# A change to a kernel

A Trainium2 kernel in raw Bass. Each change is traced through the code before it is run; then its result is given, and at the end why.

## The inputs

From the reference program:

~~~python
D_MODEL = 1024
BATCH = 1
SEQ = 1024
DEPTH = 2
N_META = 16
N_A_LAYERS = DEPTH // 2
N_B_LAYERS = DEPTH - N_A_LAYERS
SSM_GROUP = 16
SSM_GROUPS = D_MODEL // SSM_GROUP
SSM_STATE = 64
DT_MIN = 1e-3
DT_MAX = 1e-1
HEAD_DIM = 64
N_Q_HEADS = D_MODEL // HEAD_DIM
N_KV_HEADS = 4
GQA_GROUP = N_Q_HEADS // N_KV_HEADS
KV_DIM = N_KV_HEADS * HEAD_DIM
WINDOW = 128
BLOCK = 128
PAD_FRONT = BLOCK - N_META
NEG = -1e30
N_EXPERT_GROUPS = 4
EXPERTS_PER_GROUP = 8
N_EXPERTS = N_EXPERT_GROUPS * EXPERTS_PER_GROUP
TOP_K = 2
D_EXPERT = D_MODEL // 2
MOE_BLOCK = 128
RMS_EPS = 1e-6
kernel_name = 'yoco_s5_swa_sink_hier_moe'
F32 = jnp.float32
_drawn_inputs = setup_inputs
def setup_inputs(seed: int = 0) -> dict:
    key = jax.random.key(seed)
    ks = iter(jax.random.split(key, 40))
    nrm = lambda shape, s: jax.random.normal(next(ks), shape, F32) * s
    G, P, C = SSM_GROUPS, SSM_STATE, SSM_GROUP
    a_im0 = jnp.pi * jnp.arange(P, dtype=F32)
    return {
        'x': nrm((BATCH, SEQ, D_MODEL), 1.0),
        'meta_tokens': nrm((N_META, D_MODEL), 1.0),
        'norm_mix': 1.0 + nrm((DEPTH, D_MODEL), 0.02),
        'norm_ffn': 1.0 + nrm((DEPTH, D_MODEL), 0.02),
        'norm_kv': 1.0 + nrm((D_MODEL,), 0.02),
        'norm_final': 1.0 + nrm((D_MODEL,), 0.02),
        'ssm_a_re': -0.5 * jnp.exp(nrm((N_A_LAYERS, G, P), 0.05)),
        'ssm_a_im': a_im0 + nrm((N_A_LAYERS, G, P), 0.01),
        'ssm_log_dt': jax.random.uniform(next(ks), (N_A_LAYERS, G), F32,
                                         minval=math.log(DT_MIN), maxval=math.log(DT_MAX)),
        'ssm_b_re': nrm((N_A_LAYERS, G, P, C), (2 * C) ** -0.5),
        'ssm_b_im': nrm((N_A_LAYERS, G, P, C), (2 * C) ** -0.5),
        'ssm_c_re': nrm((N_A_LAYERS, G, C, P), P ** -0.5),
        'ssm_c_im': nrm((N_A_LAYERS, G, C, P), P ** -0.5),
        'ssm_d': nrm((N_A_LAYERS, D_MODEL), 1.0),
        'ssm_w_glu': nrm((N_A_LAYERS, D_MODEL, 2 * D_MODEL), D_MODEL ** -0.5),
        'w_kv': nrm((D_MODEL, 2 * KV_DIM), D_MODEL ** -0.5),
        'b_kv': nrm((2 * KV_DIM,), 0.01),
        'w_q': nrm((N_B_LAYERS, D_MODEL, D_MODEL), D_MODEL ** -0.5),
        'b_q': nrm((N_B_LAYERS, D_MODEL), 0.01),
        'attn_sinks': nrm((N_B_LAYERS, N_Q_HEADS), 1.0),
        'w_o': nrm((N_B_LAYERS, D_MODEL, D_MODEL), D_MODEL ** -0.5),
        'b_o': nrm((N_B_LAYERS, D_MODEL), 0.01),
        'moe_w_grp': nrm((DEPTH, D_MODEL, N_EXPERT_GROUPS), D_MODEL ** -0.5),
        'moe_b_grp': nrm((DEPTH, N_EXPERT_GROUPS), 0.01),
        'moe_w_exp': nrm((DEPTH, D_MODEL, N_EXPERTS), D_MODEL ** -0.5),
        'moe_b_exp': nrm((DEPTH, N_EXPERTS), 0.01),
        'moe_w_gate': nrm((DEPTH, N_EXPERTS, D_MODEL, D_EXPERT), D_MODEL ** -0.5),
        'moe_w_up': nrm((DEPTH, N_EXPERTS, D_MODEL, D_EXPERT), D_MODEL ** -0.5),
        'moe_w_down': nrm((DEPTH, N_EXPERTS, D_EXPERT, D_MODEL), D_EXPERT ** -0.5),
    }
def setup_inputs(seed=0):
    import zlib
    import numpy as np
    out = dict(_drawn_inputs(seed))
    spreads = {}
    factors = {'norm_kv': 3.253,
     'norm_final': 7.325,
     'ssm_a_re': 39.04,
     'b_q': 6.917,
     'attn_sinks': 5.462,
     'b_kv': 6.367,
     'b_o': 5.643}
    for name, (base, spread) in spreads.items():
        noise = np.random.default_rng([zlib.crc32(name.encode()), seed]).standard_normal(out[name].shape)
        drawn = base * np.exp(spread * noise) if base else spread * noise
        out[name] = __import__('jax').numpy.asarray(drawn.astype(out[name].dtype))
    for name, factor in factors.items():
        out[name] = (out[name] * factor).astype(out[name].dtype)
    return out
~~~

## The kernel

This version passes the check below. Parts that the changes do not touch are left out, as marked.

~~~python
import math
from contextlib import ExitStack
import numpy as np
import concourse.bass as bass
from concourse import mybir
F32 = mybir.dt.float32
F32R = mybir.dt.float32r
I32 = mybir.dt.int32
U32 = mybir.dt.uint32
ALU = mybir.AluOpType
ACT = mybir.ActivationFunctionType
AX = mybir.AxisListType
D = 1024
SEQ = 1024
N_META = 16
T_ALL = SEQ + N_META
P = 128
DC = D // P
XT = SEQ // P
# ... lines 20 to 22 left out
S = 64
# ... lines 24 to 35 left out
def tile_rows(i):
    return P if i < XT else N_META
def tile_chunk0(i):
    return N_META // L + i * (P // L) if i < XT else 0
# ... lines 40 to 44 left out
    def sem(name):
        sems.append(nc.alloc_semaphore(name=prefix + name))
        return sems[-1]
    ctx.callback(clear)
    return sem
def make_identity(nc, pool, ident, sem):
    nc.gpsimd.memset(ident[:], 0.0).then_inc(sem, 1)
    pool.wait_ge(sem, 1)
    nc.gpsimd.affine_select(out=ident[:], in_=ident[:], compare_op=ALU.not_equal, fill=1.0, base=0,
                            pattern=[[-1, P]], channel_multiplier=1).then_inc(sem, 1)
def phase_ssm(nc, t):
    NT = XT + 1
# ... lines 57 to 61 left out
    with ExitStack() as ctx:
        def sb(name, shape, dt=F32):
            return ctx.enter_context(nc.sbuf_tensor("ssm_" + name, shape, dt))
        sem = semaphore_source(nc, ctx, "ssm_")
        ident = sb("ident", [P, P])
# ... lines 67 to 117 left out
        ident_step, consts_set, pads_set, pool_step, dve_step = (
            sem(x) for x in ("ident_step", "consts_set", "pads_set", "pool_step", "dve_step"))
# ... lines 120 to 140 left out
        def _(sp):
# ... lines 142 to 144 left out
            sp.dma_start(gmix, t["norm_mix"][0].partition_broadcast(P)).then_inc(gmix_in, 16)
# ... lines 146 to 156 left out
            sp.dma_start(dcol[:, :], t["ssm_d"][0].rearrange("(g c) -> c g", c=C),
                         allow_slow_non_contiguous=True).then_inc(b_in, 16)
            for i in range(2, NT):
                sp.wait_ge(xn_done, i - 1)
                src = t["x"][0, i * P:(i + 1) * P, :] if i < XT else t["meta_tokens"]
# ... lines 162 to 198 left out
        def _(pool):
            nc.gpsimd.memset(mhalf[:], -0.5).then_inc(consts_set, 1)
            nc.gpsimd.memset(halfpi[:], math.pi / 2).then_inc(consts_set, 1)
            make_identity(nc, pool, ident, ident_step)
# ... lines 203 to 296 left out
        def _(dve):
            steps = [0]
            def link(ins):
                ins.then_inc(dve_step, 1)
                steps[0] += 1
                dve.wait_ge(dve_step, steps[0])
# ... lines 303 to 407 left out
            link(V.tensor_tensor(dd, ident[0:C, 0:C].unsqueeze(1).to_broadcast([C, G, C]),
# ... lines 409 to 472 left out
        def _(pe):
            T = nc.tensor
            pe.wait_ge(ident_step, 2)
            pe.wait_ge(c_in, 16 * 16)
            for part in range(2):
                for q in range(4):
                    last = T.transpose(psr[:, part, q * P:(q + 1) * P], c_raw[:, part, q, :], ident[:])
            last.then_inc(ct_done, 1)
            pe.wait_ge(aq_ready, 1)
            for q in range(4):
                last = T.transpose(psr[:, 2, q * J:(q + 1) * J], lam[:, 12 + q, :], ident[0:J, 0:J])
            last.then_inc(aq_t, 1)
            for i in range(NT):
# ... lines 486 to 489 left out
                for c in range(DC):
                    last = T.transpose(pst[:, i % 2, c * P:c * P + n], xn[0:n, i % 2, c * P:(c + 1) * P],
                                       ident[0:n, 0:n])
# ... lines 493 to 496 left out
            for j in range(J + 1):
                if j < J:
                    if j >= 2:
                        pe.wait_ge(vt_done, j - 1)
                    for q, v in enumerate((v_re, v_im)):
                        last = T.transpose(pst[:, j % 2, q * P:(q + 1) * P],
                                           v[:, j].rearrange("p k c -> p (k c)"), ident[:])
                    last.then_inc(vt_mm, 1)
                if j >= 1:
# ... lines 506 to 509 left out
                    for r in range(2):
                        for q in range(2):
                            last = T.matmul(psr[r * S:(r + 1) * S, 2 + i % 2, q * NCH:(q + 1) * NCH],
# ... lines 513 to 518 left out
            for q in range(NH):
# ... lines 520 to 522 left out
                for gi in range(4):
                    j = 4 * (q // 2) + gi
                    T.matmul(psr[0:C, q % 4, gi * P:(gi + 1) * P], bb_st[:, r, j, :],
                             (ca_re, ca_ni)[r][:, j, 0:L, :].rearrange("p k c -> p (k c)"),
                             start=True, stop=False)
                    last = T.matmul(psr[0:C, q % 4, gi * P:gi * P + C], ident[0:C, 0:C], dd[:, 2 * j + r, :],
# ... lines 529 to 532 left out
            for y in range(NY):
                if y >= 4:
                    pe.wait_ge(z_done, y - 3)
                for k, g in enumerate(y_groups(y)):
                    r, j = g % 2, g // 2
                    out = psr[:, y % 4, k * NCH:(k + 1) * NCH]
                    T.matmul(out, tm[:, g, :], uc[:, g, :], start=True, stop=False)
                    last = T.matmul(out, (ca_re, ca_ni)[r][:, j, 1:, :].rearrange("p k c -> p (k c)"),
                                    st4[:, r, j, 0:NCH], start=False, stop=True)
                last.then_inc(y_mm, 1)
def phase_glu(nc, t):
    NT = XT + 1
# ... lines 545 to 549 left out
    with ExitStack() as ctx:
        def sb(name, shape, dt=F32):
            return ctx.enter_context(nc.sbuf_tensor("glu_" + name, shape, dt))
        sem = semaphore_source(nc, ctx, "glu_")
# ... lines 554 to 567 left out
        def _(sp):
# ... lines 569 to 578 left out
            for i in range(NT):
                n = tile_rows(i)
                src = t["x"][0, i * P:(i + 1) * P, :] if i < XT else t["meta_tokens"]
# ... lines 582 to 618 left out
                    V.tensor_tensor(w_lo[:, q % 2, cs, :], w_raw[:, half].rearrange("p c v m -> p c (v m)"),
                                    w_hi[:, q % 2, cs, :].bitcast(F32), ALU.subtract).then_inc(w_lo_done, 1)
            for c in range(DC):
                dve.wait_ge(z_hi_done, c + 1)
                V.tensor_tensor(z_lo[:, c, :].rearrange("p (n s) -> p n s", s=L),
                                z_raw[:, c % 2].rearrange("p s n -> p n s"),
                                z_hi[:, c, :].bitcast(F32).rearrange("p (n s) -> p n s", s=L),
                                ALU.subtract).then_inc(z_lo_done, 1)
                if c == 1:
                    split_w(0)
            dve.wait_ge(h_in, 16 * NT)
            for q in range(NQ):
                if q + 1 < NQ:
                    split_w(q + 1)
                for i in range(NT):
                    k, n = q * NT + i, tile_rows(i)
                    dve.wait_ge(sig_done, k + 1)
                    if k >= 2:
                        dve.wait_ge(h_done, k - 1)
                    V.tensor_tensor(val[0:n, k % 2, :], acc[0:n, k % BANKS, 0:QW], sig[0:n, k % 2, :],
                                    ALU.mult).then_inc(val_done, 1)
                    dve.wait_ge(val_done, k + 1)
                    hq = h[0:n, i, q * QW:(q + 1) * QW]
                    V.tensor_tensor(hq, hq, val[0:n, k % 2, :], ALU.add).then_inc(h_done, 1)
        @block.tensor
        def _(pe):
            def products(q, i, c):
                n = tile_rows(i)
                pos = N_META + i * P if i < XT else 0
                out = acc[0:n, (q * NT + i) % BANKS, :]
                zh, zl = z_hi[:, c, pos:pos + n], z_lo[:, c, pos:pos + n]
                wh, wl = w_hi[:, q % 2, c, :], w_lo[:, q % 2, c, :]
                nc.tensor.matmul(out, zh, wh, start=(c == 0), stop=False)
                nc.tensor.matmul(out, zl, wh, start=False, stop=False)
                return nc.tensor.matmul(out, zh, wl, start=False, stop=(c == DC - 1))
            for c in range(DC):
                pe.wait_ge(z_lo_done, c + 1)
                pe.wait_ge(w_lo_done, 2 * c // DC + 1)
                for i in range(BANKS):
                    last = products(0, i, c)
                    if c == DC - 1:
                        last.then_inc(acc_done, 1)
            for q in range(NQ):
                pe.wait_ge(w_lo_done, 2 * (q + 1))
                for i in range(BANKS if q == 0 else 0, NT):
                    k = q * NT + i
                    if k >= BANKS:
                        pe.wait_ge(val_done, k - BANKS + 1)
                    for c in range(DC):
                        last = products(q, i, c)
                    last.then_inc(acc_done, 1)
# ... lines 670 to 675 stand in the diff
NO_TOKEN = 8192
def phase_moe(nc, t, layer, out=None):
    NT = XT + 1 if layer == 0 else XT
    last_layer = out is not None
    KC = DC // 2
    FW = FC // 2
    COLS = RT * N_EXP
    ROWS = SEQ + (N_META if layer == 0 else 0)
    XB = 3
    NB = 6
    h = t["h"]
    xn_dram, y_dram = t[f"xn_dram{layer}"], t[f"y_dram{layer}"]
    w_gate = t["moe_w_gate"][layer].rearrange("e (p c) f -> e p c f", c=DC)
    w_up = t["moe_w_up"][layer].rearrange("e (p c) f -> e p c f", c=DC)
    w_down = t["moe_w_down"][layer].rearrange("e (p c) d -> e p c d", c=FC)
    with ExitStack() as ctx:
        def sb(name, shape, dt=F32):
            return ctx.enter_context(nc.sbuf_tensor(f"moe{layer}_{name}", shape, dt))
        def ps(name, banks):
            return ctx.enter_context(nc.psum_tensor(f"moe{layer}_{name}", [P, banks * 512], F32))
        sem = semaphore_source(nc, ctx, f"moe{layer}_")
        ident = sb("ident", [P, P])
        ones = sb("ones", [P, P])
        tri = sb("tri", [P, P])
        mhalf = sb("mhalf", [P, 1])
        work = sb("work", [P, 6 * D])
        xn = work[:, 0:XB * D].rearrange("p (b d) -> p b d", b=XB)
        gain = work[:, 3 * D:4 * D]
# ... lines 704 to 711 stand in the diff
        gates = sb("gates", [P, 2, NT])
        w4, ohg, eg = (sb(x, [P, NT, N_GRP]) for x in ("w4", "ohg", "eg"))
        w8, sel, oh1, oh2 = (sb(x, [P, NT, E_GRP]) for x in ("w8", "sel", "oh1", "oh2"))
        big = sb("big", [P, NT, N_EXP])
        msk = sb("msk", [P, 2, NT, N_EXP])
        msum = sb("msum", [P, NT, N_EXP])
        pfx = sb("pfx", [P, NT, N_EXP])
        cum = sb("cum", [P, NT, N_EXP])
        ge = sb("ge", [P, NT, RT - 1])
        ohr = sb("ohr", [P, NT, RT])
        oh_slot = sb("oh_slot", [P, 4, P])
        iota_i = sb("iota_i", [P, COLS], I32)
        iota_p1 = sb("iota_p1", [P, 1])
        desc = sb("desc", [P, E_GRP])
        thr = sb("thr", [P, RT - 1])
        iota_r = sb("iota_r", [P, RT])
        iota_m = sb("iota_m", [P, P])
        iota_c = sb("iota_c", [P, COLS])
        code = sb("code", [P, 2, NT])
        act_f = sb("act_f", [P, COLS - N_EXP])
        act_p = sb("act_p", [P, COLS - N_EXP])
        act_o = sb("act_o", [P, COLS - N_EXP])
        ones_r = sb("ones_r", [P, COLS - N_EXP])
        over = sb("over", [P, 2])
        slot_f = sb("slot_f", [P, COLS])
        idx_out = sb("idx_out", [P, COLS], I32)
        idx_in = sb("idx_in", [P, COLS], I32)
        tile_col = sb("tile_col", [1, 2 * N_EXP], I32)
        tile_exp = sb("tile_exp", [1, 2 * N_EXP], I32)
        n_more = sb("n_more", [1, 1], I32)
        raw = sb("raw", [P, 6, KC * F])
        hi, lo = (sb(x, [P, 3, KC * F], F32R) for x in ("hi", "lo"))
        gi = sb("gi", [P, 1], I32)
        unit = sb("unit", [P, 2])
        si = sb("si", [P, 1], I32)
        xg = sb("xg", [P, D])
# ... lines 748 to 765 stand in the diff
        hi_done, lo_done, w_used = (sem(x) for x in ("hi_done", "lo_done", "w_used"))
        ix_step, xg_in, xt_mm, xt_hi, xt_lo, silu_done, hid_done, ht_mm, ht_hi, ht_lo, y_done, y_out = (
            sem(x) for x in ("ix_step", "xg_in", "xt_mm", "xt_hi", "xt_lo", "silu_done", "hid_done",
                             "ht_mm", "ht_hi", "ht_lo", "y_done", "y_out"))
        yc_in = [sem(f"yc_in{b}") for b in range(NB)]
        y_free, h_new, fin_sq, fin_rstd, fin_done, out_done = (
            sem(x) for x in ("y_free", "h_new", "fin_sq", "fin_rstd", "fin_done", "out_done"))
        yc = raw[:, :, :].rearrange("p k (c d) -> p k c d", c=2)
        EARLY = (5, 6, 7)
        def first_pieces(k):
# ... lines 776 to 781 stand in the diff
            def load(k, expert):
                if k < 4:
                    src = (w_gate, w_up)[k // 2][expert][:, KC * (k % 2):KC * (k % 2 + 1), :]
                else:
                    src = w_down[expert][:, FW * (k - 4):FW * (k - 3), :]
                sp.dma_start(raw[:, k, :].rearrange("p (c f) -> p c f", c=KC if k < 4 else FW),
                             src).then_inc(raw_in[k], 16)
            sp.dma_start(gain, t["norm_ffn"][layer].partition_broadcast(P)).then_inc(gain_in, 16)
            sp.dma_start(w_rt[:, :, 0:N_GRP],
# ... lines 791 to 798 stand in the diff
                if i < NB:
                    load(i, 0)
            for k in range(4):
                sp.wait_ge(lo_done, first_pieces(k) + 1)
                load(k, 1)
            sp.wait_ge(list_ready, 1)
            n_q = sp.value_load(n_more[0:1, 0:1], min_val=0, max_val=N_EXP) + N_EXP
            def load_of(k, tile, number):
                expert = sp.value_load(tile_exp[0:1, bass.ds(tile, 1)], min_val=0, max_val=N_EXP - 1)
                for i, kk in enumerate(k):
                    sp.wait_ge(lo_done, number + (i - NB + 1))
                    sp.wait_ge(list_ready, 1)
                    src_e = bass.ds(expert, 1)
                    if kk < 4:
                        src = (w_gate, w_up)[kk // 2][src_e][:, :, KC * (kk % 2):KC * (kk % 2 + 1), :]
                    else:
                        src = w_down[src_e][:, :, FW * (kk - 4):FW * (kk - 3), :]
                    sp.dma_start(raw[:, kk, :].rearrange("p (c f) -> p c f", c=KC if kk < 4 else FW),
                                 src.rearrange("o p c f -> (o p) c f")).then_inc(raw_in[kk], 16)
            with sp.Fori(2, n_q) as e:
                load_of(range(4), e, e * 6)
                load_of(range(4, 6), e - 1, e * 6 + 4)
            load_of(range(4, 6), n_q - 1, n_q * 6 + 4)
            if last_layer:
                sp.dma_start(gain, t["norm_final"].partition_broadcast(P)).then_inc(gain_in, 16)
            sp.wait_ge(y_free, n_q + 1)
            for i in range(NT):
                if i >= NB:
                    sp.wait_ge(h_new, 2 * (i - NB + 1))
                sp.dma_start(yc[0:rows(i), i % NB],
                             y_dram[2 * i * P:2 * (i * P + rows(i)), :].rearrange("(p k) d -> p k d", k=2)
                             ).then_inc(yc_in[i % NB], 16)
            if last_layer:
                for i in range(NT):
                    sp.wait_ge(fin_done, i + 1)
                    sp.dma_start(out[0, i * P:(i + 1) * P, :], h[:, i, :]).then_inc(out_done, 16)
                sp.wait_ge(out_done, 16 * NT)
            for b in range(XB):
                sp.wait_ge(xn_out[b], 16 * ((NT + XB - 1 - b) // XB))
        @block.gpsimd
        def _(pool):
            G_ = nc.gpsimd
            G_.memset(y[:, 0:1], 0.0).then_inc(y_free, 1)
            G_.memset(mhalf[:], -0.5).then_inc(consts_set, 1)
            make_identity(nc, pool, ident, ident_step)
            G_.memset(ones[:], 1.0).then_inc(consts_set, 1)
            G_.memset(ones_r[:], 1.0).then_inc(consts_set, 1)
            pool.wait_ge(consts_set, 2)
            G_.affine_select(out=tri[:], in_=ones[:], compare_op=ALU.is_gt, fill=0.0, base=0,
                             pattern=[[1, P]], channel_multiplier=-1).then_inc(consts_set, 1)
            n_pool = [0]
            def link(ins):
                ins.then_inc(pool_step, 1)
                n_pool[0] += 1
                pool.wait_ge(pool_step, n_pool[0])
# ... lines 854 to 869 left out
            for i in range(NT):
                pool.wait_ge(squares_done, i + 1)
                s_i, r_i = ss[0:rows(i), i:i + 1], rstd[0:rows(i), i:i + 1]
                link(G_.tensor_scalar(s_i, s_i, 1.0 / D, EPS, ALU.mult, ALU.add))
                G_.tensor_tensor(r_i, s_i, mhalf[0:rows(i), :], ALU.pow).then_inc(rstd_done, 1)
# ... lines 875 to 919 left out
        def _(act):
            A = nc.scalar
            def squares(i):
                if i:
                    act.wait_ge(squares_done, i)
                A.activation(xg[0:rows(i)], h[0:rows(i), i, :], ACT.Square,
                             accum_out=ss[0:rows(i), i:i + 1]).then_inc(squares_done, 1)
            squares(0)
            for i in range(NT):
                if i + 1 < NT:
                    squares(i + 1)
                act.wait_ge(xt_mm_r, i + 1)
                if i >= 2:
                    act.wait_ge(lg_mm, i - 1)
                n = rows(i)
                A.copy(xt_r[:, i % 2, :, 0:n],
                       ps_r[i % 2].rearrange("p (c m) -> p c m", c=DC)[:, :, 0:n]).then_inc(xt_cp_r, 1)
# ... lines 937 to 940 left out
            act.wait_ge(exp_ready, 1)
            A.activation(eg[:, :, :], eg[:, :, :], ACT.Exp).then_inc(exp_done, 1)
            act.wait_ge(exp_ready, 2)
            A.activation(col["e2"][:, :], col["e2"][:, :], ACT.Exp).then_inc(exp_done, 1)
# ... lines 945 to 955 left out
            def silu_of(e):
                act.wait_ge(w_used, 4 if isinstance(e, int) and e == 0 else e * 6 + 2)
                A.activation(silu[:, :], ps_g[:, :], ACT.Silu).then_inc(silu_done, 1)
            def hidden_hi_part(e):
                act.wait_ge(ht_mm, e + 1)
                A.copy(h_hi[:, :, :].rearrange("p c m -> p (c m)"), ps_ht[:, :]).then_inc(ht_hi, 1)
            def store_y(e, used):
                act.wait_ge(w_used, used)
                act.wait_ge(y_free, e + 1)
                A.copy(y[:, :], ps_y[:, :]).then_inc(y_done, 1)
            x_hi_part(0)
            split_hi(first_pieces(3), 3, 16)
            silu_of(0)
            x_hi_part(1)
            for k in range(3):
                split_hi(6 + k, k, 32)
            hidden_hi_part(0)
            with act.Fori(1, n_q - 1) as e:
                split_hi(e * 6 + 3, 3, e * 16 + 16)
                split_hi(e * 6 + 4, 4, e * 16)
                act.wait_ge(hid_done, e)
                silu_of(e)
                split_hi(e * 6 + 5, 5, e * 16)
                x_hi_part(e + 1)
                for k in range(3):
                    split_hi(e * 6 + 6 + k, k, e * 16 + 32)
                hidden_hi_part(e)
                store_y(e - 1, e * 6 + 6)
            split_hi(n_q * 6 - 3, 3, n_q * 16)
            split_hi(n_q * 6 - 2, 4, n_q * 16 - 16)
            act.wait_ge(hid_done, n_q - 1)
            silu_of(n_q - 1)
            split_hi(n_q * 6 - 1, 5, n_q * 16 - 16)
            for k in range(2):
                act.wait_ge(raw_in[4 + k], n_q * 16)
                act.wait_ge(w_used, n_q * 6 + k - 2)
                A.copy(hi[:, k, :], raw[:, 4 + k, :]).then_inc(hi_done, 1)
            hidden_hi_part(n_q - 1)
            store_y(n_q - 2, n_q * 6)
            store_y(n_q - 1, n_q * 6 + 2)
            if last_layer:
                for i in range(NT):
                    act.wait_ge(h_new, 2 * (i + 1))
                    if i:
                        act.wait_ge(fin_sq, i)
                    A.activation(xg[:, :], h[:, i, :], ACT.Square, accum_out=ss[:, i:i + 1]).then_inc(fin_sq, 1)
        @block.vector
        def _(dve):
            V = nc.vector
            n_dve = [0]
            def link(ins):
                ins.then_inc(dve_step, 1)
# ... lines 1008 to 1020 stand in the diff
                V.tensor_tensor(lo[:, n % 3, :], raw[:, k, :], hi[:, n % 3, :].bitcast(F32),
                                ALU.subtract).then_inc(lo_done, 3 if k == 0 else 1)
            for i in range(NT):
                n = rows(i)
                dve.wait_ge(rstd_done, i + 1)
                if i >= XB:
                    dve.wait_ge(xt_mm_r, i - XB + 1)
                    dve.wait_ge(xn_out[i % XB], 16 * (i // XB))
                V.scalar_tensor_tensor(xn[0:n, i % XB, :], h[0:n, i, :], rstd[0:n, i:i + 1], gain[0:n, :],
                                       ALU.mult, ALU.mult).then_inc(xn_done, 1)
                if i >= 2:
                    logits(i - 2)
                if i - 1 in EARLY:
                    first_lo(EARLY.index(i - 1))
            if NT - 1 in EARLY:
                first_lo(EARLY.index(NT - 1))
            logits(NT - 2)
            logits(NT - 1)
            dve.wait_ge(lg_done, NT)
            dve.wait_ge(iotas_set, 1)
            def over_last(x, n):
                return x.unsqueeze(2).to_broadcast([P, NT, n])
            def first_max(values, n, top, weights, onehot):
                link(V.reduce_max(top, values, AX.X))
                link(V.tensor_tensor(weights, values, over_last(top, n), ALU.is_equal))
                link(V.tensor_tensor(weights, weights,
                                     desc[:, E_GRP - n:].unsqueeze(1).to_broadcast([P, NT, n]), ALU.mult))
                link(V.reduce_max(col["mw"][:, :], weights, AX.X))
                link(V.tensor_tensor(onehot, weights, over_last(col["mw"][:, :], n), ALU.is_equal))
            lg_g = lg[:, :, 0:N_GRP]
            first_max(lg_g, N_GRP, col["gmax"][:, :], w4[:, :, :], ohg[:, :, :])
            V.tensor_tensor(eg[:, :, :], lg_g, over_last(col["gmax"][:, :], N_GRP), ALU.subtract).then_inc(exp_ready, 1)
            big4 = big[:, :, :].rearrange("p i (g e) -> p i g e", g=N_GRP)
            link(V.tensor_tensor(big4, lg[:, :, N_GRP:].rearrange("p i (g e) -> p i g e", g=N_GRP),
                                 ohg[:, :, :].unsqueeze(3).to_broadcast([P, NT, N_GRP, E_GRP]), ALU.mult))
            link(V.tensor_reduce(sel[:, :, :], big4.rearrange("p i g e -> p i e g"), AX.X, ALU.add))
            first_max(sel[:, :, :], E_GRP, col["m1"][:, :], w8[:, :, :], oh1[:, :, :])
            link(V.scalar_tensor_tensor(sel[:, :, :], oh1[:, :, :], -1e30, sel[:, :, :], ALU.mult, ALU.add))
            first_max(sel[:, :, :], E_GRP, col["m2"][:, :], w8[:, :, :], oh2[:, :, :])
            V.tensor_tensor(col["e2"][:, :], col["m2"][:, :], col["m1"][:, :], ALU.subtract).then_inc(exp_ready, 1)
            if NT > XT:
                link(V.tensor_scalar(col["tmpc"][:, 0:1], iota_p1[:, :], float(N_META), None, ALU.is_le))
                link(V.tensor_scalar(ohg[:, XT, :], ohg[:, XT, :], col["tmpc"][:, 0:1], None, ALU.mult))
            g_b = ohg[:, :, :].unsqueeze(3).to_broadcast([P, NT, N_GRP, E_GRP])
            for k, oh in enumerate((oh1, oh2)):
                link(V.tensor_tensor(msk[:, k].rearrange("p i (g e) -> p i g e", g=N_GRP), g_b,
                                     oh[:, :, :].unsqueeze(2).to_broadcast([P, NT, N_GRP, E_GRP]), ALU.mult))
            V.tensor_tensor(msum[:, :, :], msk[:, 0], msk[:, 1], ALU.add).then_inc(mask_ready, 1)
            dve.wait_ge(exp_done, 2)
            link(V.reduce_sum(col["pg"][:, :], eg[:, :, :], AX.X))
# ... lines 1071 to 1075 left out
            dve.wait_ge(pfx_mm, 1)
            link(V.tensor_copy(cum[:, :, :].rearrange("p i e -> p (i e)"), ps_m[:, 0:NT * N_EXP]))
# ... lines 1078 to 1116 left out
            link(V.tensor_scalar(slot_f[:, :], ps_g[:, 0:COLS], 0.0, float(NO_TOKEN), ALU.is_equal, ALU.mult))
            link(V.scalar_tensor_tensor(idx_out[:, :], ps_g[:, 0:COLS], -1.0, slot_f[:, :], ALU.add, ALU.add))
# ... lines 1119 to 1134 left out
            def hidden(e):
                dve.wait_ge(silu_done, e + 1)
                dve.wait_ge(w_used, 6 if isinstance(e, int) and e == 0 else e * 6 + 4)
                V.tensor_tensor(hid[:, :], ps_u[:, :], silu[:, :], ALU.mult).then_inc(hid_done, 1)
            def hidden_lo_part(e):
                dve.wait_ge(ht_hi, e + 1)
                V.tensor_tensor(h_lo[:, :, :].rearrange("p c m -> p (c m)"), ps_ht[:, :],
                                h_hi[:, :, :].bitcast(F32).rearrange("p c m -> p (c m)"),
                                ALU.subtract).then_inc(ht_lo, 1)
            x_lo_part(0)
            split_lo(first_pieces(3), 3, first_pieces(3) % 3)
            x_lo_part(1)
            hidden(0)
            for k in range(3):
                split_lo(6 + k, k, k)
            hidden_lo_part(0)
            with dve.Fori(1, n_q - 1) as e:
                for k in (3, 4, 5):
                    split_lo(e * 6 + k, k, k % 3)
                x_lo_part(e + 1)
                dve.wait_ge(ht_mm, e)
                hidden(e)
                for k in range(3):
                    split_lo(e * 6 + 6 + k, k, k)
                hidden_lo_part(e)
            for k in (3, 4, 5):
                split_lo(n_q * 6 - 6 + k, k, k % 3)
            dve.wait_ge(ht_mm, n_q - 1)
            hidden(n_q - 1)
            for k in range(2):
                split_lo(n_q * 6 + k, 4 + k, k)
            hidden_lo_part(n_q - 1)
            def final_scale(i):
                if i == 0:
                    dve.wait_ge(gain_in, 32)
                dve.wait_ge(fin_rstd, i + 1)
                V.scalar_tensor_tensor(h[:, i, :], h[:, i, :], rstd[:, i:i + 1], gain, ALU.mult,
                                       ALU.mult).then_inc(fin_done, 1)
            for i in range(NT):
                n = rows(i)
                dve.wait_ge(yc_in[i % NB], 16 * (i // NB + 1))
                for k in range(2):
                    V.scalar_tensor_tensor(h[0:n, i, :], yc[0:n, i % NB, k, :], gates[0:n, k, i:i + 1],
                                           h[0:n, i, :], ALU.mult, ALU.add).then_inc(h_new, 1)
                    dve.wait_ge(h_new, 2 * i + k + 1)
                if last_layer and i >= 2:
                    final_scale(i - 2)
            if last_layer:
                for i in range(NT - 2, NT):
                    final_scale(i)
        @block.tensor
        def _(pe):
            T = nc.tensor
            pe.wait_ge(ident_step, 2)
            pe.wait_ge(rt_in, 32)
# ... lines 1190 to 1201 stand in the diff
                if i >= 2:
                    pe.wait_ge(xt_cp_r, i - 1)
                for c in range(DC):
                    last = T.transpose(ps_r[i % 2][:, c * P:c * P + n],
                                       xn[0:n, i % XB, :].rearrange("p (m c) -> p c m", c=DC)[:, c, :],
                                       ident[0:n, 0:n])
# ... lines 1208 to 1217 stand in the diff
            for m in range(2 * NT):
                i, k = m % NT, m // NT
                pe.wait_ge(oh_done, m + 1)
                T.matmul(ps_g[:, 0:COLS], oh_slot[:, m % 4, :], vk[:, k, i].rearrange("p r e -> p (r e)"),
                         start=(m == 0), stop=(m == 2 * NT - 1)).then_inc(slot_mm, 1)
            pe.wait_ge(over_ready, 1)
            T.transpose(ps_ht[0:1, 0:P], over[:, 0:1], ident[:])
            T.transpose(ps_ht[0:1, P:2 * P], over[:, 1:2], ident[:]).then_inc(over_t, 1)
            pe.wait_ge(list_ready, 1)
            n_q = pe.value_load(n_more[0:1, 0:1], min_val=0, max_val=N_EXP) + N_EXP
            def transpose_x(e):
                pe.wait_ge(xg_in, e * 16 + 16)
                for c in range(DC):
                    last = T.transpose(ps_xt[:, c * P:(c + 1) * P],
                                       xg[:, :].rearrange("p (m c) -> p c m", c=DC)[:, c, :], ident[:])
                last.then_inc(xt_mm, 1)
            def transpose_hidden(e):
                pe.wait_ge(hid_done, e + 1)
                for c in range(FC):
                    last = T.transpose(ps_ht[:, c * P:(c + 1) * P],
                                       hid[:, :].rearrange("p (m c) -> p c m", c=FC)[:, c, :], ident[:])
                last.then_inc(ht_mm, 1)
            def products(out, x_h, x_l, w_h, w_l, first, final):
                T.matmul(out, x_h, w_h, start=first, stop=False)
                T.matmul(out, x_l, w_h, start=False, stop=False)
                return T.matmul(out, x_h, w_l, start=False, stop=final)
            def gate_up(e, number, slots):
                pe.wait_ge(xt_lo, e + 1)
                for k in range(4):
                    pe.wait_ge(lo_done, number(k) + 1)
                    dst = ps_g if k < 2 else ps_u
                    for c in range(KC):
                        cc = KC * (k % 2) + c
                        last = products(dst[:, :], x_hi[:, cc, :], x_lo[:, cc, :],
                                        hi[:, slots[k], c * F:(c + 1) * F], lo[:, slots[k], c * F:(c + 1) * F],
                                        cc == 0, cc == DC - 1)
                    last.then_inc(w_used, 3 if isinstance(number(k), int) and number(k) == 2 else 1)
            def down(e, number, slots=(1, 2)):
                pe.wait_ge(ht_lo, e + 1)
                for k in range(2):
                    pe.wait_ge(lo_done, number(k) + 1)
                    s = slots[k]
                    for c in range(FW):
                        cc = FW * k + c
                        for half in range(2):
                            w = slice(c * D + 512 * half, c * D + 512 * half + 512)
                            last = products(ps_y[:, 512 * half:512 * half + 512], h_hi[:, cc, :], h_lo[:, cc, :],
                                            hi[:, s, w], lo[:, s, w], cc == 0, cc == FC - 1)
                    last.then_inc(w_used, 1)
            transpose_x(0)
# ... lines 1268 to 1280 left out
DH = 64
# ... lines 1282 to 1287 left out
TOK = XT * P + N_META
def phase_project(nc, t):
    NT = XT + 1
# ... lines 1291 to 1295 left out
    with ExitStack() as ctx:
        def sb(name, shape, dt=F32):
            return ctx.enter_context(nc.sbuf_tensor("prj_" + name, shape, dt))
        sem = semaphore_source(nc, ctx, "prj_")
        ident = sb("ident", [P, P])
# ... lines 1301 to 1321 left out
        def jobs(n):
            if n < K_P:
                return [(0, 512), (512, 512), (XT * P, N_META)]
# ... lines 1325 to 1331 left out
        def _(sp):
# ... lines 1333 to 1339 left out
            sp.dma_start(bk[:, :], t["b_kv"][0:KV].rearrange("(c p) -> p c", p=P),
                         allow_slow_non_contiguous=True).then_inc(bias_in, 16)
            sp.dma_start(bq[:, :], t["b_q"][0].rearrange("(c p) -> p c", p=P),
                         allow_slow_non_contiguous=True).then_inc(bias_in, 16)
            sp.dma_start(bv[:, :], t["b_kv"][KV:].partition_broadcast(P)).then_inc(bias_in, 16)
# ... lines 1345 to 1355 left out
        def _(pool):
            nc.gpsimd.memset(mhalf[:], -0.5).then_inc(const_set, 1)
            make_identity(nc, pool, ident, ident_step)
# ... lines 1359 to 1401 left out
        def _(dve):
# ... lines 1403 to 1426 left out
            for n in range(NP):
# ... lines 1428 to 1430 left out
                for at, m in jobs(n):
                    dve.wait_ge(acc_done, k + 1)
                    a = acc[:, k % 4, :]
                    if n < K_P:
                        for r in range(2):
                            rows = slice(r * DH, (r + 1) * DH)
                            last = V.tensor_scalar(k_t[rows, 2 * n + r, at:at + m], a[rows, 0:m],
                                                   bk[rows, n:n + 1], None, ALU.add)
                    elif n < V_P:
                        last = V.tensor_tensor(v_sb[0:m, at // P, :], a[0:m, 0:KV], bv[0:m, :], ALU.add)
                    else:
                        last = V.tensor_scalar(q_t[:, n - V_P, at:at + m], a[:, 0:m], bq[:, n - V_P:n - V_P + 1],
# ... lines 1443 to 1448 left out
        def _(pe):
            T = nc.tensor
            pe.wait_ge(ident_step, 2)
            for i in range(NT):
# ... lines 1453 to 1456 left out
                for c in range(DC):
                    last = T.transpose(ps_x[:, i % 2, c * P:c * P + n],
                                       xn[0:n, i % 2, :].rearrange("p (m c) -> p c m", c=DC)[:, c, :],
                                       ident[0:n, 0:n])
# ... lines 1461 to 1463 left out
            for n in range(NP):
                pe.wait_ge(w_lo_done, n + 1)
                for at, m in jobs(n):
                    if k >= 4:
                        pe.wait_ge(acc_free, k - 3)
                    for c in range(DC):
                        xh, xl = x_hi[:, c, at:at + m], x_lo[:, c, at:at + m]
# ... lines 1471 to 1477 left out
                        for s, (stationary, moving) in enumerate(pairs):
                            last = T.matmul(out, stationary, moving, start=(c == 0 and s == 0),
# ... lines 1480 to 1482 left out
def phase_attend(nc, t):
    H2 = 2
    NS = XT * DC
    h, q_t, k_t, v_sb = t["h"], t["q_t"], t["k_t"], t["v_sb"]
    with ExitStack() as ctx:
        def sb(name, shape, dt=F32):
            return ctx.enter_context(nc.sbuf_tensor("att_" + name, shape, dt))
        def ps(name, shape):
            return ctx.enter_context(nc.psum_tensor("att_" + name, shape, F32))
        sem = semaphore_source(nc, ctx, "att_")
        ident = sb("ident", [P, P])
# ... lines 1494 to 1514 left out
        sc_mm, sm_done, nm_done, exp_done, rinv_done, norm_done, pt_mm, pt_done, pv_mm, o_hi_done, o_lo_done, y_mm, h_done = (
            sem(x) for x in ("sc_mm", "sm_done", "nm_done", "exp_done", "rinv_done", "norm_done", "pt_mm",
# ... lines 1517 to 1519 left out
        def y_bank(i, half):
            return ps_s[:, 0, :] if (i, half) == (XT - 1, 1) else ps_y[:, :]
        block = ctx.enter_context(nc.Block())
        @block.sync
        def _(sp):
            sp.dma_start(sinks[:, :], t["attn_sinks"][0].partition_broadcast(P)).then_inc(small_in, 16)
            sp.dma_start(b_o[:, :], t["b_o"][0].partition_broadcast(P)).then_inc(bo_in, 16)
# ... lines 1527 to 1531 left out
        def _(pool):
            make_identity(nc, pool, ident, ident_step)
# ... lines 1534 to 1543 left out
            for s in range(NS):
                c, i = s % DC, s // DC
                if s >= 2:
                    pool.wait_ge(exp_done, 2 * (s - 1))
# ... lines 1548 to 1553 left out
        def _(act):
            A = nc.scalar
            def exps(s):
# ... lines 1557 to 1559 left out
                for r in range(2):
                    A.activation(pr[:, s % 2, r, 0:1 + width(s)], sm[:, s % 2, r, 0:1 + width(s)], ACT.Exp,
                                 bias=nm[:, s % 2, r:r + 1],
                                 accum_out=rs[:, s % 2, r:r + 1]).then_inc(exp_done, 1)
# ... lines 1564 to 1589 left out
        def _(dve):
            V = nc.vector
            def scores(s):
                dve.wait_ge(sc_mm, s + 1)
                if s >= 2:
                    dve.wait_ge(exp_done, 2 * (s - 1))
# ... lines 1596 to 1602 left out
            def normalize(s):
                dve.wait_ge(exp_done, 2 * (s + 1))
# ... lines 1605 to 1638 left out
            add_projection(XT - 2, 1)
            o_lo_part(NS - 1)
            for half in range(2):
                add_projection(XT - 1, half)
        @block.tensor
        def _(pe):
            T = nc.tensor
            def scores(s):
# ... lines 1647 to 1652 left out
                for out, rows in zip(outs, halves):
                    T.matmul(out[:, N_META:N_META + w], q_t[rows, c, i * P:(i + 1) * P], k_t[rows, c // 2, lo:lo + w],
                             start=True, stop=True)
                for out, rows in zip(outs, halves):
                    last = T.matmul(out[:, 0:N_META], q_t[rows, c, i * P:(i + 1) * P], k_t[rows, c // 2, XT * P:TOK],
                                    start=True, stop=True)
                last.then_inc(sc_mm, 1)
            def transpose_weights(s):
# ... lines 1661 to 1665 left out
                for r in range(H2):
                    p = pr[:, s % 2, r, :]
                    T.transpose(ps_t[:, r, 0:P], p[:, own:own + P], ident[:])
                    if i:
                        T.transpose(ps_t[:, r, P:2 * P], p[:, 1 + N_META:1 + N_META + P], ident[:])
                    last = T.transpose(ps_t[0:N_META, r, 2 * P:3 * P], p[:, 1:1 + N_META], ident[:])
                last.then_inc(pt_mm, 1)
            def outputs(s):
# ... lines 1674 to 1680 left out
                for r in range(H2):
                    T.matmul(outs[r], v_sb[:, i, vc], w[r][:, 0:P], start=True, stop=False)
                if i:
                    for r in range(H2):
                        T.matmul(outs[r], v_sb[:, i - 1, vc], w[r][:, P:2 * P], start=False, stop=False)
                for r in range(H2):
                    last = T.matmul(outs[r], v_sb[0:N_META, XT, vc], w[r][0:N_META, 2 * P:], start=False, stop=True)
                last.then_inc(pv_mm, 1)
            def project(i, half, cs):
# ... lines 1690 to 1692 left out
                if cs[0] == 0 and 2 * i + half and (i, half) != (XT - 1, 1):
                    pe.wait_ge(h_done, 2 * i + half)
                y = y_bank(i, half)
                for c in cs:
                    oh, ol = o_hi[:, i % 2, c, :], o_lo[:, i % 2, c, :]
                    wh, wl = (w[:, c, 512 * half:512 * half + 512] for w in (wo_hi, wo_lo))
                    T.matmul(y, oh, wh, start=(c == 0), stop=False)
                    T.matmul(y, ol, wh, start=False, stop=False)
                    last = T.matmul(y, oh, wl, start=False, stop=(c == DC - 1))
# ... lines 1702 to 1716 left out
            for half in range(2):
                project(XT - 1, half, range(DC))
def program(nc, arrays):
# ... lines 1720 to 1726 left out
    with ExitStack() as ctx:
        t["h"] = ctx.enter_context(nc.sbuf_tensor("h", [P, XT + 1, D], F32))
        phase_glu(nc, t)
        phase_moe(nc, t, 0)
        with ExitStack() as att:
            t["q_t"] = att.enter_context(nc.sbuf_tensor("q_t", [P, DC, SEQ], F32))
            t["k_t"] = att.enter_context(nc.sbuf_tensor("k_t", [P, N_KV, TOK], F32))
            t["v_sb"] = att.enter_context(nc.sbuf_tensor("v_sb", [P, XT + 1, KV], F32))
# ... lines 1735 to 1745 left out
~~~

## The check

Each version is built for the chip and then run in the instruction-level simulator with its race detector on. The run must end, and the outputs must be finite and agree with the reference within bounds. A version can fail by a data race, a semaphore race, a deadlock, NaN or inf, wrong values, a read of memory that it has not written, or a refusal by the build. The simulator fills memory that was never written with NaN and refuses most reads of bytes that still belong to an earlier tile.

## Change 1, to the kernel above

~~~diff
--- before.py
+++ after.py
@@ -670,6 +670,7 @@
 N_GRP = 4
 E_GRP = 8
 N_EXP = N_GRP * E_GRP
+N_LG = N_GRP + N_EXP
 F = D // 2
 FC = F // P
 RT = -(-T_ALL // P)
@@ -704,8 +705,7 @@
         xt_r = work[:, 4 * D:6 * D].rearrange("p (b c m) -> p b c m", b=2, c=DC)
         vk = work[:, 0:2 * NT * COLS].rearrange("p (k i r e) -> p k i r e", k=2, i=NT, e=N_EXP)
         w_rt = sb("w_rt", [P, DC, N_GRP + N_EXP])
-        b_rt = sb("b_rt", [P, N_GRP + N_EXP])
-        lg = sb("lg", [P, NT, N_GRP + N_EXP])
+        b_rt = sb("b_rt", [N_LG, 1])
         ss = sb("ss", [P, NT])
         rstd = sb("rstd", [P, NT])
         col = {x: sb(x, [P, NT]) for x in ("gmax", "mw", "pg", "m1", "m2", "e2", "pos", "rt", "tmpc", "jpos1", "jpos2")}
@@ -748,18 +748,20 @@
         x_hi, x_lo = (sb(f"x_{x}", [P, DC, P], F32R) for x in ("hi", "lo"))
         silu = sb("silu", [P, F])
         hid = sb("hid", [P, F])
+        lg_t = hid[0:N_LG, :].rearrange("n (b m) -> n b m", m=P)
         h_hi, h_lo = (sb(f"h_{x}", [P, FC, P], F32R) for x in ("hi", "lo"))
         y = sb("y", [P, D])
         ps_g, ps_u, ps_ht, ps_m = ps("ps_g", 1), ps("ps_u", 1), ps("ps_ht", 1), ps("ps_m", 1)
         ps_y, ps_xt = ps("ps_y", 2), ps("ps_xt", 2)
         ps_r = (ps_xt, ps_y)
+        lg = ps_u[:, 0:NT * N_LG].rearrange("p (i n) -> p i n", n=N_LG)
         ident_step, consts_set, rt_in, b_rt_in, gain_in, squares_done, pool_step, rstd_done, xn_done = (
             sem(x) for x in ("ident_step", "consts_set", "rt_in", "b_rt_in", "gain_in", "squares_done",
                              "pool_step", "rstd_done", "xn_done"))
         xn_out = [sem(f"xn_out{b}") for b in range(XB)]
-        xt_mm_r, xt_cp_r, lg_mm, lg_done, exp_ready, exp_done, dve_step, mask_ready, pfx_mm = (
-            sem(x) for x in ("xt_mm_r", "xt_cp_r", "lg_mm", "lg_done", "exp_ready", "exp_done", "dve_step",
-                             "mask_ready", "pfx_mm"))
+        xt_mm_r, xt_cp_r, lg_mm, lg_biased, lg_done, exp_ready, exp_done, dve_step, mask_ready, pfx_mm = (
+            sem(x) for x in ("xt_mm_r", "xt_cp_r", "lg_mm", "lg_biased", "lg_done", "exp_ready", "exp_done",
+                             "dve_step", "mask_ready", "pfx_mm"))
         iotas_set, oh_done, slot_mm, over_ready, over_t, list_ready = (
             sem(x) for x in ("iotas_set", "oh_done", "slot_mm", "over_ready", "over_t", "list_ready"))
         raw_in = [sem(f"raw_in{k}") for k in range(6)]
@@ -776,6 +778,8 @@
             return 2 + k
         def rows(i):
             return tile_rows(i)
+        def lg_buffer(i):
+            return i % 3 if i < XT else 3
         block = ctx.enter_context(nc.Block())
         @block.sync
         def _(sp):
@@ -791,8 +795,10 @@
                          t["moe_w_grp"][layer].rearrange("(p c) n -> p c n", c=DC)).then_inc(rt_in, 16)
             sp.dma_start(w_rt[:, :, N_GRP:],
                          t["moe_w_exp"][layer].rearrange("(p c) n -> p c n", c=DC)).then_inc(rt_in, 16)
-            sp.dma_start(b_rt[:, 0:N_GRP], t["moe_b_grp"][layer].partition_broadcast(P)).then_inc(b_rt_in, 16)
-            sp.dma_start(b_rt[:, N_GRP:], t["moe_b_exp"][layer].partition_broadcast(P)).then_inc(b_rt_in, 16)
+            sp.dma_start(b_rt[0:N_GRP, :], t["moe_b_grp"][layer].rearrange("(n o) -> n o", o=1),
+                         allow_slow_non_contiguous=True).then_inc(b_rt_in, 16)
+            sp.dma_start(b_rt[N_GRP:, :], t["moe_b_exp"][layer].rearrange("(n o) -> n o", o=1),
+                         allow_slow_non_contiguous=True).then_inc(b_rt_in, 16)
             for i in range(NT):
                 sp.wait_ge(xn_done, i + 1)
                 sp.dma_start(xn_dram[i * P:i * P + rows(i), :], xn[0:rows(i), i % XB, :]).then_inc(xn_out[i % XB], 16)
@@ -1008,13 +1014,16 @@
                 n_dve[0] += 1
                 dve.wait_ge(dve_step, n_dve[0])
             if NT > XT:
-                link(V.memset(lg[:, XT, :], 0.0))
+                link(V.memset(lg_t[:, lg_buffer(XT), :], 0.0))
             dve.wait_ge(gain_in, 16)
             dve.wait_ge(b_rt_in, 32)
             def logits(i):
                 dve.wait_ge(lg_mm, i + 1)
-                V.tensor_tensor(lg[0:rows(i), i, :], ps_m[0:rows(i), 0:N_GRP + N_EXP], b_rt[0:rows(i), :],
-                                ALU.add).then_inc(lg_done, 1)
+                at = P * (i % 2)
+                if 3 <= i < XT:
+                    dve.wait_ge(lg_done, i - 2)
+                V.tensor_scalar(lg_t[:, lg_buffer(i), 0:rows(i)], ps_m[0:N_LG, at:at + rows(i)], b_rt[:, 0:1], None,
+                                ALU.add).then_inc(lg_biased, 1)
             def first_lo(k):
                 n = first_pieces(k)
                 dve.wait_ge(hi_done, n + 1)
@@ -1190,12 +1199,16 @@
             def tile_logits(i):
                 n = rows(i)
                 pe.wait_ge(xt_cp_r, i + 1)
-                if i:
-                    pe.wait_ge(lg_done, i)
+                if i >= 2:
+                    pe.wait_ge(lg_biased, i - 1)
+                at = P * (i % 2)
                 for c in range(DC):
-                    last = T.matmul(ps_m[0:n, 0:N_GRP + N_EXP], xt_r[:, i % 2, c, 0:n], w_rt[:, c, :],
+                    last = T.matmul(ps_m[0:N_LG, at:at + n], w_rt[:, c, :], xt_r[:, i % 2, c, 0:n],
                                     start=(c == 0), stop=(c == DC - 1))
                 last.then_inc(lg_mm, 1)
+            def turn_logits(i):
+                pe.wait_ge(lg_biased, i + 1)
+                T.transpose(lg[:, i, :], lg_t[:, lg_buffer(i), :], ident[0:N_LG, 0:N_LG]).then_inc(lg_done, 1)
             for i in range(NT):
                 n = rows(i)
                 pe.wait_ge(xn_done, i + 1)
@@ -1208,10 +1221,13 @@
                 last.then_inc(xt_mm_r, 1)
                 if i >= 1:
                     tile_logits(i - 1)
+                if i >= 2:
+                    turn_logits(i - 2)
             tile_logits(NT - 1)
+            turn_logits(NT - 2)
+            turn_logits(NT - 1)
             pe.wait_ge(mask_ready, 1)
             pe.wait_ge(consts_set, 4)
-            pe.wait_ge(lg_done, NT)
             m2 = msum[:, :, :].rearrange("p i e -> p (i e)")
             T.matmul(ps_ht[:, 0:NT * N_EXP], tri[:], m2, start=True, stop=True)
             T.matmul(ps_m[:, 0:NT * N_EXP], ones[:], m2, start=True, stop=True).then_inc(pfx_mm, 1)
~~~

### Trace

**1. The hunks.**
- `N_LG = 36` is added.
- `b_rt` becomes `[36, 1]`. The SBUF tensor `lg` is removed.
- `lg_t` is a view of `hid[0:36, :]`, four buffers of 128 columns (F = 512). `lg` is a view of `ps_u[:, 0:NT*36]` in PSUM. The semaphore `lg_biased` is new.
- `lg_buffer(i)` gives `i % 3` for token tiles and 3 for the meta tile.
- The two bias DMAs load columns into `b_rt[0:4]` and `b_rt[4:36]`, still on `b_rt_in`.
- Vector: the memset moves to `lg_t[:, 3, :]`. `logits(i)` reads `ps_m[0:36, at:at+rows]`, with `at = P * (i % 2)`, writes `lg_t`, increments `lg_biased`, and waits on `lg_done`.
- Tensor: `tile_logits` swaps its operands, writes `ps_m[0:36, at:at+n]`, and its wait becomes `lg_biased >= i - 1`. `turn_logits` transposes `lg_t` into `lg` and increments `lg_done`.
- Tensor loop: the `turn_logits` calls are added, and `pe.wait_ge(lg_done, NT)` before the prefix matmuls is removed.

**2. Shapes and legality.** The matmul takes `w_rt[:, c, :]` (128 × 36) as stationary and `xt_r[..., 0:n]` (128 × n) as moving, so the output is 36 × n, as written. The transpose takes 36 × 128 with `ident[0:36, 0:36]` and gives 128 × 36, which is `lg[:, i, :]`. `lg` spans 9 × 36 = 324 columns in layer 0, inside the 512 of one bank. The `tensor_scalar` has one PSUM input, and all three operands start at partition 0. Each later reader of `lg` (`reduce_max`, `is_equal`, `subtract`, the `big4` product) takes one PSUM tensor input and runs on VectorE. GpSimd does not touch `lg` in the printed lines.

**3. Program order on TensorE and VectorE (layer 0, NT = 9).** Write X for the transposes of `xn`, L for `tile_logits`, T for `turn_logits`.
- TensorE: X0; X1 L0; X2 L1 T0; X3 L2 T1; …; X8 L7 T6; L8 T7 T8.
- VectorE: xn0, xn1, xn2, logits(0), xn3, logits(1), …, xn8, logits(6), logits(7), logits(8).

Is there a cycle? T0 waits for `lg_biased >= 1`, from logits(0), which needs `lg_mm >= 1` from L0, earlier on TensorE. logits(0) follows xn2, which waits only on `rstd_done`. xn3 waits for `xt_mm_r >= 1`, met by X0. logits(3) waits for `lg_done >= 1` from T0, which needs only logits(0). logits(7) waits for `lg_done >= 5` from T4. L8 waits for `lg_biased >= 7` from logits(6), which follows xn8 and needs L6 and T3. Every wait points backwards, so the printed lines form no cycle.

**4. `ps_m`, by address.** L(i) writes columns 0–127 for even i and 128–255 for odd i. L2 rewrites the columns of L0 after `lg_biased >= 1`, so logits(0) has read them. L5 waits for `lg_biased >= 4`, which covers logits(3), the last reader of its half. By address each reuse is ordered.

**5. `ps_m`, by bank.** `ps("ps_m", 1)` allocates 512 fp32 columns, one bank, and both halves lie in it on partitions 0–35. The old wait `pe.wait_ge(lg_done, i)` held L(i) until logits(i−1) had finished with the bank. The new wait holds L(i) only until logits(i−2) has finished. Does anything else keep L(i) apart from logits(i−1)?
- L1 and logits(0): `if i >= 2` skips the wait for L1. L1 waits only for `xt_cp_r >= 2`, a ScalarE copy that depends on X1. TensorE also passes `xn_done >= 3` for X2, which xn2 raises, and logits(0) comes after xn2 on VectorE. logits(0) waits for `lg_mm >= 1` and nothing from L1. T0, with its `lg_biased >= 1`, stands after L1. Both instructions are therefore released by xn2 and run unordered.
- L2 and logits(1): ahead of L2 TensorE has seen `lg_biased >= 1` (T0 and its own wait) and `xn_done >= 4`. logits(1) follows xn3 and raises `lg_biased` to 2, which TensorE first awaits in T1, after L2. Unordered again.
- Middle trip, L5 and logits(4): TensorE has `lg_biased >= 4` from T3; logits(4) gives 5, awaited in T4 after L5.
- Last trip, L8 and logits(7): `lg_biased >= 7` covers logits(6); T7 follows L8.

The Trainium skill, "PSUM — Partial Sum Buffer", states that a TensorE write and a VectorE read on one bank and quadrant collide even on disjoint columns, and that guarding must go by bank, not by address. Every trip from L1 on leaves a TensorE write of `ps_m` unordered against a VectorE read of the same bank, in quadrants 0 and 1. This is a bank conflict.

**6. Written bits in `ps_m`.** `start=(c == 0)` of L(i) clears the bits of the bank but keeps the data of the other half. The eight matmuls of one L are consecutive on TensorE, so no two groups are open together, and the sums are sound.

**7. `lg_t` buffers.** logits(3) overwrites buffer 0, read by T0, after `lg_done >= 1`. logits(7) overwrites buffer 1 after `lg_done >= 5`, which T4 raises. The meta tile writes columns 0–15 of buffer 3; the linked memset has filled all 128 columns, and T8 waits for `lg_biased >= 9`, so no unwritten byte is read. The later write of `hid` in `hidden(0)` stands behind `dve.wait_ge(lg_done, NT)` on VectorE.

**8. `ps_u` as `lg`.** All T write before the first read, through `dve.wait_ge(lg_done, NT)`. The last reader is the linked `big4` product. The next writer, `gate_up`, follows `pe.wait_ge(mask_ready, 1)`, raised after that link. The meta tile's rows 16–127 of `lg` hold zeros, as the mask by `tmpc` expects.

**9. The removed wait.** `pe.wait_ge(lg_done, NT)` guarded the prefix matmul into `ps_m` against the last bias add. T(NT−1) now waits for `lg_biased >= NT` earlier in the TensorE stream, which covers that read. Lines 1078 to 1116 are left out, and any use of `lg` or `b_rt` there cannot be checked.

**10. Bias load.** Two DMAs add 16 each to `b_rt_in`, and VectorE waits for the full 32 before the first logits call. Partitions 0–3 and 4–35 together cover `b_rt`, in the column order of `w_rt`.

**11. Weighing.** Shapes, buffer reuse, first writes and wait cycles close in steps 2 to 4 and 6 to 10. Step 5 stays open: `tile_logits(i)` writes the single bank `ps_m` with no order against `logits(i - 1)` reading its other half, first at L1 against logits(0) in layer 0. The missing order holds on every schedule, though an actual overlap in time depends on timing. A refusal by the build is possible but no printed line shows one. The forecast is a data race in the form of a PSUM bank conflict on `ps_m`.

Verdict before the run: it fails with a data race (chance of passing: 25 in 100).

### Result

The version failed with a data race.

~~~text
PsumBankConflict: PSUM bank conflict (core 0): DVE READ(moe0_ps_m) and the earlier PE WRITE(moe0_ps_m) both use PSUM bank 3, partitions 0-31, and nothing orders them: the earlier instruction is PE instruction #1434 and engine DVE is only synchronized with PE instructions through #1420.
Prior Instruction I-4323 :  PE Matmult out=[dt.float32@moe0_ps_m_set+128:[[512, 36], [1, 128]]] in=[dt.float32@moe0_work_set+5760:[[6144, 128], [1, 128]], dt.float32@moe0_w_rt_set+180:[[288, 128], [1, 36]]] start_tensor_calc=False stop_tensor_calc=False tile_size=(128, 64) tile_position=(0, 0) 
Current Instruction I-3894 : DVE TensorScalarPtr wait:S[moe0_lg_mm]>=1 out=[dt.float32@moe0_hid_set:[[512, 36], [1, 128]]] in=[dt.float32@moe0_ps_m_set:[[512, 36], [1, 128]], dt.float32@moe0_b_rt_set:[[1, 36], [1, 1]]] op0=AluOpType.add reverse0=False op1=AluOpType.bypass reverse1=False apply_transpose=False is_tensor_scalar_addr=False is_scalar_tensor_tensor=False is_tensor_tensor_scan=False negate_second_output=False  update:S[moe0_lg_biased]++1
~~~

## Trying a fix

Step 5 found it: PE #1434 is `tile_logits(1)` writing `ps_m` at column 128, and DVE I-3894 is `logits(0)` reading column 0, both in bank 3; DVE knows PE only through #1420. Alternate tiles need different banks; `ps_g` is otherwise unused in the printed routing loop.

~~~diff
--- before.py
+++ after.py
@@ -755,4 +755,5 @@
         ps_y, ps_xt = ps("ps_y", 2), ps("ps_xt", 2)
         ps_r = (ps_xt, ps_y)
+        ps_l = (ps_m, ps_g)
         lg = ps_u[:, 0:NT * N_LG].rearrange("p (i n) -> p i n", n=N_LG)
         ident_step, consts_set, rt_in, b_rt_in, gain_in, squares_done, pool_step, rstd_done, xn_done = (
@@ -1020,8 +1021,7 @@
             def logits(i):
                 dve.wait_ge(lg_mm, i + 1)
-                at = P * (i % 2)
                 if 3 <= i < XT:
                     dve.wait_ge(lg_done, i - 2)
-                V.tensor_scalar(lg_t[:, lg_buffer(i), 0:rows(i)], ps_m[0:N_LG, at:at + rows(i)], b_rt[:, 0:1], None,
+                V.tensor_scalar(lg_t[:, lg_buffer(i), 0:rows(i)], ps_l[i % 2][0:N_LG, 0:rows(i)], b_rt[:, 0:1], None,
                                 ALU.add).then_inc(lg_biased, 1)
             def first_lo(k):
@@ -1202,7 +1202,6 @@
                 if i >= 2:
                     pe.wait_ge(lg_biased, i - 1)
-                at = P * (i % 2)
                 for c in range(DC):
-                    last = T.matmul(ps_m[0:N_LG, at:at + n], w_rt[:, c, :], xt_r[:, i % 2, c, 0:n],
+                    last = T.matmul(ps_l[i % 2][0:N_LG, 0:n], w_rt[:, c, :], xt_r[:, i % 2, c, 0:n],
                                     start=(c == 0), stop=(c == DC - 1))
                 last.then_inc(lg_mm, 1)
~~~

Neighbouring tiles now use separate banks, and `lg_biased >= i - 1` orders each reuse of a bank after its last read. `turn_logits(NT - 1)` waits for every bias add before `ps_m` takes the prefix sums and `ps_g` the slot sums. No space or semaphore is added. The risk is a left-out line that uses `ps_g`, `hid` or `lg` in a conflicting way, or a second fault hidden by the first. Chance of passing: 87 in 100.

The patched version passed the check.

The run confirms that the separate banks close the fault and that no second one shows in this check; the patched version was not run on a chip. The patch cures the fault: the wait stays two tiles back, so the overlap that the change allows is kept. Different banks are not the only mend: a TensorE wait for `lg_biased >= i` ahead of tile i's matmuls, from tile 1 on, would order the pair too (not run), but would give up that overlap. It gives up only the second half of `ps_m`, and takes `ps_g` during routing instead. No other printed place needs the same mend.

## Why change 1 failed

The rule comes from the Trainium skill, "PSUM — Partial Sum Buffer": a TensorE write and a VectorE read of one bank and quadrant need an order, even on disjoint columns.

Before the change, `pe.wait_ge(lg_done, i)` held each tile's matmuls until the bias add of the tile before had read `ps_m`.

By that page, an overlap in time on a chip raises `PSUM_COLLISION` (status 1004) and can corrupt the logits read (not run).

The trace in hindsight. Step 5 decided it: it moved from address to bank and named the pair of instructions that the run reported.

The result settles the doubt of step 11 about a refusal by the build, since the version was built and ran. Step 3 left `first_lo` and the `xn_out` waits out of its cycle check; the patched version keeps the same waits and ends in the simulator. Step 9 declared its left-out lines; the patched version passed with those lines in place. The trace named no second fault, and the patched version's run showed none.

To carry over. When a change double-buffers a matmul output in PSUM and relaxes the TensorE wait from the previous tile to two tiles back, check that the two buffers lie in different banks or in different 32-partition quadrants, or that something else orders the two engines. Two column ranges of one 512-column fp32 bank in the same quadrant still need an order between the write of tile i and the read of tile i − 1.
